# Two-tile transformer forward pass with pooled, hybrid, latent attention and gathered experts

A Trainium2 kernel in raw Bass, and a series of changes to it. Each change is traced through the code, then its result is given.

`order()` builds one list of steps, and every engine walks that list and runs its own handler for each step. TensorE draws PSUM banks from a ring of six with `take`, fills them and raises `full[b]`; ScalarE or VectorE copies a bank out and raises `emptied[b]`, which TensorE awaits before it uses the bank again. The sync queue loads weights into six slots, each guarded by `w_landed` and `w_free`, and the GpSimd queue gathers expert rows into a ring of `row` buffers. `together` spreads the expert steps over the dense steps in proportion to their units. Expert rows are summed by diagonal matmuls into `ybank` or added to `x` by VectorE, with counts such as `chosen`, `dotted`, `weighted`, `summed` and `row_added` between the engines.

## The inputs

The reference program's inputs, by name, type and shape:

~~~text
x: float32 [1, 256, 1024]
c: float32 [1, 1024]
positions: int32 [1, 256]
w_ada: float32 [1, 1024, 6144]
b_ada: float32 [1, 6144]
g_pre_mix: float32 [1, 1024]
g_post_mix: float32 [1, 1024]
g_pre_ffn: float32 [1, 1024]
g_post_ffn: float32 [1, 1024]
w_in: float32 [1, 1024, 2560]
w_pool: float32 [1, 4, 64, 64]
b_pool: float32 [1, 4, 64]
pool_scale: float32 [1, 256]
w_out: float32 [1, 512, 1024]
w_up: float32 [1, 1024, 5632]
conv_w: float32 [1, 3, 2816]
conv_b: float32 [1, 2816]
w_down: float32 [1, 2816, 1024]
positions_2: int32 [1, 256]
attn_norm_2: float32 [2, 1024]
ffn_norm_2: float32 [2, 1024]
final_norm_2: float32 [1024]
hyb_w_in_2: float32 [1, 1024, 2760]
hyb_w_out_2: float32 [1, 1024, 1024]
mla_w_in_2: float32 [1, 1024, 1056]
mla_q_norm_2: float32 [1, 768]
mla_kv_norm_2: float32 [1, 256]
mla_w_uq_2: float32 [1, 768, 1536]
mla_w_ukv_2: float32 [1, 256, 2048]
mla_w_out_2: float32 [1, 1024, 1024]
peer_w_q_2: float32 [2, 1024, 2048]
peer_sub_keys_2: float32 [2, 8, 2, 128, 128]
peer_u_2: float32 [2, 16384, 1024]
peer_v_2: float32 [2, 16384, 1024]
~~~

## The kernel

This version passes the check below. Parts that the changes do not touch are left out, as marked.

~~~python
import numpy as np
import concourse.bass as bass
from concourse import mybir
from collections import deque
from contextlib import ExitStack
F32 = mybir.dt.float32
U32 = mybir.dt.uint32
I32 = mybir.dt.int32
ALU = mybir.AluOpType
ACT = mybir.ActivationFunctionType
AX = mybir.AxisListType
D = 1024
NEG = -1.0e30
LOW = -3.0e38
EPS = 1e-6
D_FF = 2816
NG = 14
NW = 6
NH = 9
NB = 6
C_ID, C_MASK, C_FREQ, C_SGN, C_IOTA, C_END = 0, 128, 1152, 1264, 1376, 1392
PROJ = {
# ... lines 23 to 28 left out
    "muq": (768, [(512 * i, 512) for i in range(3)]),
    "mkv": (256, [(512 * i, 512) for i in range(4)]),
    "mlo": (D, [(0, 512), (512, 512)]),
    "wq": (D, [(512 * i, 512) for i in range(4)]),
}
SPOTS = {0: (0, 512), 512: (1536, 64), 640: (512, 512), 1152: (1664, 64), 1224: (1024, 512), 1736: (1792, 512)}
def by_vector(j):
    return j % 4 == 3
ROUNDS = [(l, tile, hd) for l in range(2) for tile in range(2) for hd in range(8)]
def order():
    steps = []
    def put(*step):
        steps.append(step)
    def ada():
        for i in range(12):
            put("ada", i, 0)
            yield
            if i not in (0, 4):
                put("total", i - 1)
            put("ada", i, 1)
            if i not in (0, 4):
                put("finish", i - 1)
            if i == 3:
                put("total", 3)
                put("finish", 3)
            yield
        put("total", 11)
        put("finish", 11)
        yield
    def projection(name, tiles):
        K, cols = PROJ[name[0]]
        for c in range(len(cols)):
            for k0 in range(0, K // 128, 4):
                for t in tiles:
                    put("mm", name, tiles, c, k0, t)
                    yield 0.85 * min(4, K // 128 - k0)
            for t in tiles:
                put("evac", name, c, t)
    def attention(name, units, cost):
        for u in range(units + 2):
            if u < units:
# ... lines 70 to 75 left out
    def first(t):
        put("norm", f"x{t}")
        yield 3.0
        put("hT", f"x{t}")
        yield 3.0
        yield from projection(("win", t), (t,))
        put("pm", t)
        yield 4.0
        put("aqk", t)
        yield 4.0
        put("py", t)
        yield 3.0
        yield from attention(("a1", t), 4, 6.0 + 3.0 * t)
        put("fold", 0)
        put("cat", t)
        yield 2.0
        yield from projection(("wo", t), (t,))
        put("norm", f"y{t}")
        yield 3.0
        put("add", f"y{t}")
        yield 3.0
        put("norm", f"f{t}")
        yield 3.0
        put("hT", f"f{t}")
        yield 3.0
        for ch in range(12):
            if ch < 11:
                put("upm", ch, t)
            if ch:
                put("up", ch - 1, t)
            yield 8.0
        put("fold", 1)
        yield from projection(("dn", t), (t,))
        put("norm", f"g{t}")
        yield 3.0
        put("add", f"g{t}")
        yield 3.0
# ... lines 113 to 117 left out
        next(mods)
    now = first(0)
    next(now)
    next(mods)
    put("angles")
    for n, _ in enumerate(now):
        if n % 2 or n > 11:
            next(mods, None)
        if n == 27:
            put("late")
    def hybrid(t):
        put("norm", f"h{t}")
        yield 3.0
        put("hT", f"h{t}")
        yield 3.0
        yield from projection(("hyi", t), (t,))
        put("hqk", t)
        yield
        put("index", t)
        yield
        yield from attention(("hy", t), 16, 3.0 + 1.5 * t)
        put("obT", "hy", t)
        yield from projection(("hyo", t), (t,))
    def mla(t):
        put("norm", f"m{t}")
        yield 3.0
        put("hT", f"m{t}")
        yield 3.0
        yield from projection(("mli", t), (t,))
        put("norm", f"m{t}q")
        put("norm", f"m{t}kv")
        put("lin", t)
        yield from projection(("muq", t), (t,))
        yield from projection(("mkv", t), (t,))
        put("mrope", t)
        put("mqk", t)
        yield
        yield from attention(("ml", t), 16, 3.0 + 1.5 * t)
        put("obT", "ml", t)
        yield from projection(("mlo", t), (t,))
    def choose(t, l):
        put("norm", f"c{t}{l}")
        yield 3.0
        put("hT", f"c{t}{l}")
        yield 3.0
        put("keys", t, l)
        def pick(g):
            for part, units in enumerate((3.0, 3.0, 2.5, 2.5, 2.5, 2.5, 0.5)):
                put("pick", t, l, g, part)
                yield units
        picking = iter(())
        for g in range(4):
            for k0 in (0, 4):
                put("mm", ("wq", t, l), (t,), g, k0, t)
                yield 3.4
                for _, units in zip(range(4), picking):
                    yield units
            put("qturn", t, l, g)
            picking = pick(g)
        yield from picking
    experts = []
    waiting = []
    for now, past in zip(ROUNDS + [None], [None] + ROUNDS):
        for j in range(16):
            if now:
                experts.append(waiting + [("u", *now, j)])
                waiting = []
            if past:
                experts.append(waiting + [("v", *past, j)])
                waiting = []
        if now:
            waiting = [("gate", *now)]
    at = [0]
    def upto(n):
        while at[0] < min(n, len(experts)):
            steps.extend(experts[at[0]])
            at[0] += 1
    def pieces(*gens):
        n, found = len(steps), []
        for gen in gens:
            for units in gen:
                found.append((steps[n:], units or 1.0))
                del steps[n:]
            found.append((steps[n:], 0.0))
            del steps[n:]
        return found
    def together(until, dense):
        first, spent, total = at[0], 0.0, sum(units for _, units in dense)
        for part, units in dense:
            steps.extend(part)
            spent += units
            upto(min(until, first + int((until - first) * spent / total)))
        upto(until)
    for _ in hybrid(0):
        pass
    dense = pieces(choose(0, 0))
    n = next(n for n, (part, _) in enumerate(dense) if ("pick", 0, 0, 0, 6) in part)
    for part, _ in dense[:n + 1]:
        steps.extend(part)
    together(16 + 32 * 7, dense[n + 1:] + pieces(first(1), hybrid(1), choose(1, 0)))
    upto(16 + 32 * 8)
    together(16 + 32 * 15, pieces(mla(0), choose(0, 1)))
    upto(16 + 32 * 16)
    together(16 + 32 * 23, pieces(mla(1), choose(1, 1)))
    upto(16 + 32 * 24)
    put("norm", "fin0")
    upto(10 ** 6)
    put("norm", "fin1")
    return steps
class Lane:
    def __init__(self, eng):
        self.e, self.met = eng, {}
    def wait_ge(self, sem, n):
        if self.met.get(id(sem), 0) < n:
            self.met[id(sem)] = n
            self.e.wait_ge(sem, n)
def program(nc, a, out):
    ctx = ExitStack()
    with ctx:
        def sb(name, cols, dt=F32):
            return ctx.enter_context(nc.sbuf_tensor(name, [128, cols], dt))
        def sem(name):
            return ctx.enter_context(nc.semaphore(name))
        PS = ctx.enter_context(nc.psum_tensor("PS", [128, 4096], F32))
# ... lines 242 to 276 left out
        def mask(g, t):
            return consts[:, C_MASK + 256 * g + 128 * (1 - t):C_MASK + 256 * g + 256]
# ... lines 279 to 311 left out
        vproj = [keep[:, 4480:5248], proj[:, 1792:2560]]
        cat = [h[t][:, 0:512] for t in range(2)]
        mixT = [h[t][0:64, 512:1024] for t in range(2)]
        gT = fb[:, 0:2816].rearrange("p (j s) -> p j s", j=22)
        conv = [fb[:, 2816 + 256 * i:3072 + 256 * i] for i in range(4)]
        ybuf = fb[:, 3840:4864]
        upb = [ybuf[:, 512 * i:512 * i + 512] for i in range(2)]
        gbuf = [keep[:, 5248 + 260 * i:5508 + 260 * i].rearrange("p (j s) -> p j s", j=2) for i in range(3)]
        angb = work[:, 0:1120].rearrange("p (b t c) -> p b t c", b=5, t=2)
        pj = work[:, 3072:5632]
        kT6 = keep[:, 0:1536].rearrange("p (b s) -> p b s", b=6)
        vals = keep[:, 1536:2688].rearrange("p (t c) -> p t c", t=2)
        hqT = hTs[:, 0:1536].rearrange("p (b s) -> p b s", b=12)
# ... lines 325 to 338 left out
        def counted(kinds):
            return {s: n for n, s in enumerate((s for s in steps if s[0] in kinds), 1)}
        norm_n = {s[1]: n for s, n in counted(("norm",)).items()}
        h_n = {s[1]: n for n, s in enumerate(
            (s for s in steps if s[0] == "norm" and s[1][0] not in "yg"), 1)}
        x_n = {s[1]: n for s, n in counted(("add",)).items()}
        unit_n = {s[1:]: n for s, n in counted(("score",)).items()}
        chosen_n = {s[1:4]: n for s, n in counted(("pick",)).items() if s[4] == 6}
        chosen_n = {key: n // 7 for key, n in chosen_n.items()}
        dot_n = {s[1:]: n for s, n in counted(("u",)).items()}
        sum_n = {s[1:]: n for n, s in enumerate((s for s in steps if s[0] == "v" and not by_vector(s[4])), 1)}
        add_n = {s[1:]: n for n, s in enumerate((s for s in steps if s[0] == "v" and by_vector(s[4])), 1)}
        round_n = {r: n for n, r in enumerate(ROUNDS, 1)}
        last_of = [("v", l, t, 7, 15) for l, t in ((0, 0), (0, 1), (1, 0), (1, 1))]
        y_n = {(s[1], s[2]): n for n, s in enumerate(last_of, 1)}
        roped_n = {}
        for s in steps:
            if s[0] == "evac" and (s[1][0], s[2]) == ("win", 3) or s[0] == "mrope" or (
# ... lines 357 to 369 left out
        for s in steps:
            if s[0] == "ada":
                loads.append((s, 1))
            elif s[0] == "mm" and s[5] == s[2][0]:
                loads.append((("mm", s[1], s[3], s[4]), 1))
            elif s[0] == "keys":
                loads.append((s, 1))
            elif s[0] == "pm":
                loads.append((s, 4 + s[1]))
            elif s[0] == "upm":
                loads += [((*s, g), 2) for g in range(2)]
        w_at, w_before, tally = {}, {}, [0] * NW
        for n, (key, parts) in enumerate(loads):
            tally[n % NW] += 16 * parts
            w_at[key] = (n % NW, tally[n % NW])
            w_before[key] = loads[n - NW][0] if n >= NW else None
# ... lines 386 to 388 left out
        def norm_small(name):
            at = 32 + 16 * (norm_n[name] % 8)
            return [small[:, at + i:at + i + 1] for i in range(8)]
        def unit_small(name, u):
            at = 160 + 8 * (unit_n[(name, u)] % 16)
            return small[:, at:at + 8]
# ... lines 395 to 424 left out
        def unit_blocks(name, u):
            t = name[1]
            return (t + 1) * (3 if name[0] == "a1" else 1)
        def tensor_engine(eng):
# ... lines 429 to 431 left out
            def take(key, who=None):
                b = taken[0] % NB
                taken[0] += 1
                if filled[b]:
                    pe.wait_ge(emptied[b], filled[b])
                filled[b] += 1
                if who is None:
                    taken[1] += 1
                    who = "act" if taken[1] % taken[2] else "vec"
                use[key] = (b, filled[b], who)
                return b, PS[:, 512 * b:512 * b + 512]
            def ready(key):
                b, n, _ = use[key]
                pe.wait_ge(emptied[b], n)
            def turn(key, srcs, who=None):
                for i0 in range(0, len(srcs), 4):
                    b, ps = take((*key, i0), who)
                    grp = srcs[i0:i0 + 4]
                    c = grp[0].shape[1]
                    for i, s in enumerate(grp):
                        ins = pe.e.transpose(ps[0:c, 128 * i:128 * i + 128], s, ident)
                    ins.then_inc(full[b], 1)
            def start():
                pe.wait_ge(l_first, 32)
                b, ps = take("c", "vec")
                pe.e.transpose(ps[:, 0:8], crow, ident[0:8, 0:8]).then_inc(full[b], 1)
            def columns():
                pe.wait_ge(l_cols, 128)
                b, ps = take("cols", "vec")
                pe.e.transpose(ps[:, 0:112], cw[0:112, :], ident[0:112, 0:112])
                pe.e.transpose(ps[:, 112:176], cw2[0:64, :], ident[0:64, 0:64]).then_inc(full[b], 1)
# ... lines 463 to 472 left out
            def hturn(name, *_):
                t = int(name[1])
                pe.wait_ge(h_ready, h_n[name])
                turn(("hT", name), [h[t][:, 128 * i:128 * i + 128] for i in range(8)],
                     "act" if name[0] == "c" else "vec")
# ... lines 478 to 536 left out
            def aqk(t):
                pe.wait_ge(roped, roped_n[("evac", ("win", t), 3, t)])
                turn(("q", t), [proj[:, 256 + 128 * i:384 + 128 * i] for i in range(6)])
                turn(("k", t), [proj[:, 1024 + 128 * i:1152 + 128 * i] for i in range(6)])
            def py(t):
                s, _ = w_at[("pm", t)]
                wp = wring[0:64, 2048 * s + 1536:2048 * s + 1792]
                ready(("pm", t))
                b, ps = take(("py", t), "vec")
                for g in range(4):
                    ins = pe.e.matmul(ps[:, 64 * g:64 * g + 64], mixT[t][:, 128 * g:128 * g + 128],
                                      wp[:, 64 * g:64 * g + 64], start=True, stop=True)
                ins.then_inc(full[b], 1)
            def score(name, u):
                t, segs, _, _ = unit(name, u)
                if u == 0 and name[0] == "a1":
# ... lines 553 to 564 left out
                for g, (q, k, _, _) in enumerate(segs):
                    b, ps = take(("score", name, u, g), "vec")
                    pe.e.matmul(ps[:, 0:nk], q, k[:, 0:nk], start=True, stop=True).then_inc(full[b], 1)
            def attturn(name, u):
                buf = unit_bufs(name, u)[0]
                pe.wait_ge(exp_done, unit_n[(name, u)])
                turn(("pt", name, u), [buf[:, 128 * i:128 * i + 128] for i in range(unit_blocks(name, u))])
            def value(name, u):
                t, segs, _, _ = unit(name, u)
                nb = unit_blocks(name, u)
# ... lines 575 to 580 left out
                for i in range(nb):
                    ins = pe.e.matmul(ps[:, 0:64], pt[:, i, :], segs[i // (t + 1)][2](i % (t + 1)), start=(i == 0),
                                      stop=(i == nb - 1))
                ins.then_inc(full[b], 1)
            def catturn(t):
                for u in range(4):
                    ready(("value", ("a1", t), u))
                turn(("catT", t), [cat[t][:, 128 * i:128 * i + 128] for i in range(4)])
            def upm(ch, t):
                b, ps = take(("upm", ch, t), "act")
                for i0 in (0, 4):
                    ready(("hT", f"f{t}", i0))
                for g in range(2):
                    key = ("upm", ch, t, g)
                    sl, landed = w_at[key]
                    pe.wait_ge(w_landed[sl], landed)
                    for k in range(4):
                        ins = pe.e.matmul(ps, hTB[:, 4 * g + k, :], slot[sl][:, k, :], start=(g == 0 and k == 0),
                                          stop=(g == 1 and k == 3))
                    if g:
                        ins.then_inc(full[b], 1)
                        w_free[key] = (full[b], use[("upm", ch, t)][1])
                    else:
                        ins.then_inc(w_read, 1)
                        pe.read = pe.read + 1
                        w_free[key] = (w_read, pe.read)
            def up(ch, t):
                ready(("upm", ch, t))
                b, ps = take(("up", ch, t), "vec")
                for i in range(4):
                    ins = pe.e.transpose(ps[:, 128 * i:128 * i + 128], upb[ch % 2][:, 128 * i:128 * i + 128], ident)
                ins.then_inc(full[b], 1)
            def hqk(t):
                taken[2] = 4
                pe.wait_ge(roped, roped_n[("evac", ("hyi", t), 5, t)])
                turn(("hq", t), [pj[:, 128 * i:128 * i + 128] for i in range(12)])
                turn(("hk", t), [pj[:, 1536 + 128 * i:1664 + 128 * i] for i in range(6)])
            def index(t):
# ... lines 619 to 623 left out
                for g in range(8):
                    r = 64 * (g % 2)
                    b, ps = take(("index", t, g), "act")
                    pe.e.matmul(ps[:, 0:nk], hqT[r:r + 64, 4 + g // 2, :], kT6[r:r + 64, 1, 0:nk], start=True,
                                stop=True).then_inc(full[b], 1)
            def obT(name, t):
                ob = work[:, 4608:5632] if name == "hy" else work[:, 3072:4096]
                for u in range(16):
                    ready(("value", (name, t), u))
                turn(("obT", name, t), [ob[:, 128 * i:128 * i + 128] for i in range(8)])
            def linturn(t):
                pe.wait_ge(h_ready, h_n[f"m{t}kv"])
                turn(("lin", t), [lin[:, 128 * i:128 * i + 128] for i in range(8)], "vec")
            def mqk(t):
                pe.wait_ge(roped, roped_n[("mrope", t)])
                turn(("mq", t), [qf[:, 96 * i:96 * i + 96] for i in range(16)])
                turn(("mk", t), [kf[:, i, :] for i in range(16)])
            def keys(t, l):
                s, landed = w_at[("keys", t, l)]
                pe.wait_ge(w_landed[s], landed)
                kv = wring[:, 2048 * s:2048 * s + 2048].rearrange("p (b c) -> p b c", b=16)
                turn(("ky", t, l), [kv[:, i, :] for i in range(16)], "act")
                w_free[("keys", t, l)] = (full[use[("ky", t, l, 12)][0]], use[("ky", t, l, 12)][1])
            def qturn(t, l, g):
                ready(("mm", ("wq", t, l), g, t))
                turn(("cq", t, l, g), [qc[:, 128 * j:128 * j + 128] for j in range(4)], "act")
                ready(("cq", t, l, g, 0))
                ready(("ky", t, l, 4 * g))
                b, ps = take(("pick", t, l, g), "vec")
                for j in range(4):
                    ins = pe.e.matmul(ps[:, 128 * j:128 * j + 128], cqT[:, 4 * g + j, :], kyT[:, 4 * g + j, :],
                                      start=True, stop=True)
                ins.then_inc(full[b], 1)
            def expert(l, t, hd, j):
                if by_vector(j):
                    return
                n = sum_n[(l, t, hd, j)]
                i, landed, _ = ring[("v", l, t, hd, j)]
                if (hd, j) == (0, 0) and y_n[(l, t)] > 1:
                    pe.wait_ge(y_added, y_n[(l, t)] - 1)
                pe.wait_ge(diag_ready, n)
                pe.wait_ge(row_landed[i], landed)
                d = diags[:, 128 * (n % 4):128 * (n % 4) + 128]
                first, last = (hd, j) == (0, 0), (hd, j) == (7, 14)
                pe.e.matmul(ybank[0], d, row[i][:, 0:512], start=first, stop=last)
                pe.e.matmul(ybank[1], d, row[i][:, 512:1024], start=first, stop=last).then_inc(summed, 1)
            does = {"start": start, "columns": columns, "total": total, "hT": hturn, "mm": mm, "pm": pm, "aqk": aqk,
                    "py": py, "score": score, "turn": attturn, "value": value, "cat": catturn, "upm": upm, "up": up, "hqk": hqk,
                    "index": index, "obT": obT, "lin": linturn, "mqk": mqk, "keys": keys, "qturn": qturn, "v": expert}
            for s in steps:
                if s[0] in does:
                    does[s[0]](*s[1:])
        def emptying(lane, me, copy):
            def arrived(key):
                b, n, _ = use[key]
                lane.wait_ge(full[b], n)
                return PS[:, 512 * b:512 * b + 512]
            def freed(key, ins):
                ins.then_inc(emptied[use[key][0]], 1)
                return emptied[use[key][0]], use[key][1]
            def there(key):
                b, n, _ = use[key]
                lane.wait_ge(emptied[b], n)
            def turned(key, n, dst, before=None):
                for i0 in range(0, n, 4):
                    if use[(*key, i0)][2] == me:
                        if before:
                            before()
                        m = min(4, n - i0)
                        d = dst(i0, m)
                        ps = arrived((*key, i0))
                        freed((*key, i0), copy(d, ps[0:d.shape[0], 0:128 * m].rearrange("p (b q) -> p b q", q=128)))
            def hturn(name):
                if name[0] == "c":
                    turned(("hT", name), 8, lambda i0, n: hT[:, i0:i0 + n, :])
            def evac(name, c, t):
                key = ("mm", name, c, t)
                if use[key][2] != me or name[0] in ("hyo", "mlo") or name[0] == "hyi" and c < 6:
# ... lines 702 to 723 left out
                freed(key, copy(dst, ps))
            def pm(t):
                if use[("pm", t)][2] == me:
                    freed(("pm", t), copy(mixT[t], arrived(("pm", t))[0:64, :]))
            def aqk(t):
                turned(("q", t), 6, lambda i0, n: qT[:, i0:i0 + n, :])
                turned(("k", t), 6, lambda i0, n: kT[:, i0:i0 + n, 128 * t:128 * t + 128])
            def attturn(name, u):
                pt, back = unit_bufs(name, u)[2:]
                ptv = pt.rearrange("p (b q) -> p b q", q=128)
                def before():
                    if u >= back:
                        arrived(("value", name, u - back))
                turned(("pt", name, u), unit_blocks(name, u), lambda i0, n: ptv[:, i0:i0 + n, :], before)
            def catturn(t):
                turned(("catT", t), 4, lambda i0, n: hTB[:, i0:i0 + n, :])
            def upm(ch, t):
                if use[("upm", ch, t)][2] == me:
                    ps = arrived(("upm", ch, t))
                    if ch >= 2:
                        arrived(("up", ch - 2, t))
                    freed(("upm", ch, t), copy(upb[ch % 2], ps))
            def hqk(t):
                turned(("hq", t), 12, lambda i0, n: hqT[:, i0:i0 + n, :])
                turned(("hk", t), 6, lambda i0, n: kT6[:, i0:i0 + n, 128 * t:128 * t + 128])
            def obT(name, t):
                turned(("obT", name, t), 8, lambda i0, n: hT[:, i0:i0 + n, :])
            def mqk(t):
                turned(("mq", t), 16, lambda i0, n: mqT[:, i0:i0 + n, :])
                turned(("mk", t), 16, lambda i0, n: mkT[0:96, i0:i0 + n, 128 * t:128 * t + 128])
            does = {"hT": hturn, "evac": evac, "pm": pm, "aqk": aqk, "turn": attturn, "cat": catturn, "upm": upm, "hqk": hqk, "obT": obT, "mqk": mqk}
            return arrived, freed, there, turned, does
        def norm_of(name):
            t = int(name[3] if name[:3] == "fin" else name[1])
            if name[0] in "yg":
                return t, ybuf, D, None, None, h[t]
            if name[2:] == "q":
                return t, lin[:, 0:768], 768, None, lin[:, 0:768], h[t][:, 0:768]
            if name[2:] == "kv":
                return t, lin[:, 768:1024], 256, None, lin[:, 768:1024], h[t][:, 768:1024]
            return t, x[t], D, late[int(name[2])] if name[0] == "c" else late[
                2] if name[:3] == "fin" else None, h[t], h[t]
        def scalar_engine(eng):
            ac = Lane(eng)
            def copy(dst, src):
                return ac.e.activation(dst, src, ACT.Copy)
            arrived, freed, there, turned, does = emptying(ac, "act", copy)
            def start():
                s = small[:, 448:480]
                there("c")
                ac.e.activation(s[:, 0:8], cT8, ACT.Exp, scale=-1.0).then_inc(silu_exp, 1)
# ... lines 775 to 802 left out
            def angles():
                for n, dst in enumerate((ss, cc), 1):
                    ac.wait_ge(angle, n)
                    ac.e.activation(dst, angb[:, 2, :, :], ACT.Sin).then_inc(sin_done, 1)
            def score(name, u):
                t, segs, scale, _ = unit(name, u)
                s = unit_small(name, u)
                p = unit_bufs(name, u)[0][:, 0:128 * unit_blocks(name, u)]
                ac.wait_ge(top_ready, unit_n[(name, u)])
                ac.e.activation(p, p, ACT.Exp, bias=s[:, 4:5], scale=scale, accum_out=s[:, 5:6]).then_inc(exp_done, 1)
            def up(ch, t):
                n = 11 * t + ch
                g = gbuf[ch % 3]
                gp = arrived(("up", ch, t))[:, 0:256].rearrange("p (j s) -> p j s", j=2)
                if n >= 3:
                    ac.wait_ge(conv_done, n - 2)
                if t:
                    ac.e.activation(g[:, :, 0:2], edge[:, ch, :, :], ACT.Copy)
                else:
                    ac.e.activation(edge[:, ch, :, :], gp[:, :, 126:128], ACT.Copy)
                ac.e.activation(g[:, :, 2:130], gp, ACT.Copy).then_inc(gate_out, 1)
                ac.wait_ge(conv_done, n + 1)
                ac.e.activation(conv[ch % 4], conv[ch % 4], ACT.Gelu_apprx_tanh).then_inc(ffn_act, 1)
# ... lines 826 to 833 left out
            def keys(t, l):
                turned(("ky", t, l), 16, lambda i0, n: kyT[:, i0:i0 + n, :])
            def qturn(t, l, g):
                key = ("mm", ("wq", t, l), g, t)
                ps = arrived(key)
                freed(key, copy(qc, ps))
                turned(("cq", t, l, g), 4, lambda i0, n: cqT[:, 4 * g:4 * g + 4, :])
            def pick(t, l, g, part):
                if part == 4:
                    ga = sel_g[:, 128 * t + 32 * g:128 * t + 32 * g + 32]
                    ac.wait_ge(gate_in, chosen_n[(t, l, g)])
                    ac.e.activation(ga, ga, ACT.Exp).then_inc(gate_exp, 1)
            def gate(l, t, hd):
                c0 = 128 * t + 16 * hd
                ac.wait_ge(dotted, 16 * round_n[(l, t, hd)])
                ac.e.activation(acts[:, c0:c0 + 16], acts[:, c0:c0 + 16], ACT.Gelu).then_inc(act_done, 1)
            def expert(l, t, hd, j):
                if by_vector(j):
                    return
                c = 128 * t + 16 * hd + j
                n = sum_n[(l, t, hd, j)]
                d = diags[:, 128 * (n % 4):128 * (n % 4) + 128]
                ac.wait_ge(weighted, round_n[(l, t, hd)])
                if n > 4:
                    ac.wait_ge(summed, n - 4)
                ac.e.activation(d, ident, ACT.Copy, scale=acts[:, c:c + 1]).then_inc(diag_ready, 1)
            own = {"start": start, "norm": norm, "angles": angles, "score": score, "up": up,
                   "index": index, "keys": keys, "qturn": qturn, "pick": pick, "gate": gate, "v": expert}
# ... lines 862 to 867 left out
        def vector_engine(eng):
# ... lines 869 to 871 left out
            def done(ins):
                count[0] += 1
                ins.then_inc(vec, 1)
                return vec, count[0]
            def so_far():
                if count[0]:
                    ve.wait_ge(vec, count[0])
            arrived, freed, there, turned, does = emptying(ve, "vec", lambda d, s: e.tensor_copy(d, s))
            def start():
# ... lines 881 to 889 left out
                e.memset(small[:, 20:22], 1.0).then_inc(ones_ready, 1)
            def columns():
                ps = arrived("cols")
                freed("cols", e.tensor_copy(vecs[:, 0:176], ps[:, 0:176]))
            def by_gain(key, at):
                for i0 in (0, 4):
                    ps = arrived((*key, i0))
                    freed((*key, i0), e.tensor_tensor(
                        hT[:, i0:i0 + 4, :], ps.rearrange("p (b q) -> p b q", q=128),
                        norm_cols[:, at + i0:at + i0 + 4].unsqueeze(2).to_broadcast([128, 4, 128]), ALU.mult))
# ... lines 900 to 913 left out
            def linturn(t):
                by_gain(("lin", t), 16)
# ... lines 916 to 949 left out
            def newton(c):
                ve.wait_ge(*done(e.reciprocal(c[3], c[2])))
                ve.wait_ge(*done(e.tensor_tensor(c[4], c[3], c[3], ALU.mult)))
                ve.wait_ge(*done(e.tensor_tensor(c[5], c[4], c[1], ALU.mult)))
                ve.wait_ge(*done(e.tensor_scalar(c[6], c[5], -0.5, 1.5, ALU.mult, ALU.add)))
                ve.wait_ge(*done(e.tensor_tensor(c[7], c[3], c[6], ALU.mult)))
# ... lines 956 to 976 left out
            def angles():
# ... lines 978 to 986 left out
                MG = 12582912.0
                PI = float(np.nextafter(np.float32(np.pi), np.float32(0)))
# ... lines 989 to 1089 left out
            def attturn(name, u):
                s = unit_small(name, u)
                ve.wait_ge(exp_done, unit_n[(name, u)])
                done(e.reciprocal(s[:, 6:7], s[:, 5:6]))
            def value(name, u):
                t, _, _, dst = unit(name, u)
                s = unit_small(name, u)
                so_far()
                ps = arrived(("value", name, u))
                freed(("value", name, u), e.tensor_scalar(dst, ps[:, 0:64], s[:, 6:7], None, ALU.mult))
# ... lines 1100 to 1107 left out
            def up(ch, t):
                n = 11 * t + ch
                if n == 0:
                    for g in gbuf:
                        done(e.memset(g[:, :, 0:2], 0.0))
                acc_, g = conv[ch % 4], gbuf[ch % 3]
                ve.wait_ge(gate_out, n + 1)
                so_far()
                for j in range(2):
                    jj = 2 * ch + j
                    acc = acc_[:, 128 * j:128 * j + 128]
                    ve.wait_ge(*done(e.tensor_scalar(acc, g[:, j, 2:130], cwT[:, 44 + jj:45 + jj],
                                                     cwT[:, 66 + jj:67 + jj], ALU.mult, ALU.add)))
                    ve.wait_ge(*done(e.scalar_tensor_tensor(acc, g[:, j, 1:129], cwT[:, 22 + jj:23 + jj], acc,
                                                            ALU.mult, ALU.add)))
                    ins = e.scalar_tensor_tensor(acc, g[:, j, 0:128], cwT[:, jj:jj + 1], acc, ALU.mult, ALU.add)
                    if j:
                        ins.then_inc(conv_done, 1)
                    else:
                        done(ins)
                ps = arrived(("up", ch, t))
                ve.wait_ge(ffn_act, n + 1)
                freed(("up", ch, t), e.tensor_tensor(gT[:, 2 * ch:2 * ch + 2, :],
                                                     acc_.rearrange("p (j s) -> p j s", j=2),
                                                     ps[:, 256:512].rearrange("p (j s) -> p j s", j=2), ALU.mult))
# ... lines 1133 to 1253 left out
            def dot(l, t, hd, j):
                i, landed, _ = ring[("u", l, t, hd, j)]
                c = 128 * t + 16 * hd + j
                ve.wait_ge(h_ready, h_n[f"c{t}{l}"])
                ve.wait_ge(row_landed[i], landed)
                e.tensor_tensor_reduce(row[i], row[i], h[t], 1.0, 0.0, ALU.mult, ALU.add,
                                       acts[:, c:c + 1]).then_inc(dotted, 1)
            def gate(l, t, hd):
                c0 = 128 * t + 16 * hd
                ve.wait_ge(act_done, round_n[(l, t, hd)])
                ve.wait_ge(chosen, chosen_n[(t, l, hd // 2)])
                e.tensor_tensor(acts[:, c0:c0 + 16], acts[:, c0:c0 + 16], sel_g[:, c0:c0 + 16],
                                ALU.mult).then_inc(weighted, 1)
            def expert(l, t, hd, j):
                if not by_vector(j):
                    return
                n, (i, landed, _) = add_n[(l, t, hd, j)], ring[("v", l, t, hd, j)]
                c = 128 * t + 16 * hd + j
                ve.wait_ge(weighted, round_n[(l, t, hd)])
                ve.wait_ge(row_landed[i], landed)
                if n > 1:
                    ve.wait_ge(row_added, n - 1)
                e.scalar_tensor_tensor(x[t], row[i], acts[:, c:c + 1], x[t], ALU.mult,
                                       ALU.add).then_inc(row_added, 1)
                if (hd, j) == (7, 15):
                    ve.wait_ge(row_added, n)
                    ve.wait_ge(summed, sum_n[(l, t, 7, 14)])
                    for n in range(2):
                        xn = x[t][:, 512 * n:512 * n + 512]
                        ins = e.tensor_tensor(xn, ybank[n], xn, ALU.add)
                    ins.then_inc(y_added, 1)
# ... lines 1285 to 1294 left out
        def sync_engine(eng):
            sp = Lane(eng)
            def weights(key, parts):
                s, _ = w_at[key]
                if w_before[key]:
                    sp.wait_ge(*w_free[w_before[key]])
                for col, w, r0, nk, c0, n in parts:
                    src = w[r0:r0 + 128 * nk, c0:c0 + n].rearrange("(k p) n -> p k n", p=128)
                    sp.e.dma_start(slot[s][:, 0:nk, col:col + n], src).then_inc(w_landed[s], 16)
            def group(landed, *pairs):
                for dst, src in pairs:
                    sp.e.dma_start(dst, src).then_inc(landed, 16)
            def start():
                group(l_first, (crow, a["c"].rearrange("o (r c) -> (o r) c", c=128)), (ident, a["consts"][:, 0:128]))
            def columns():
                group(l_cols, (cw[0:66, :], a["conv_w"][0].rearrange("t (j c) -> (t j) c", c=128)),
                      (cw[66:88, :], a["conv_b"].rearrange("o (j c) -> (o j) c", c=128)),
# ... lines 1312 to 1316 left out
                      (cw2[56:64, :], a["g_pre_ffn"].rearrange("o (j c) -> (o j) c", c=128)))
            def ada(i, g):
                weights(("ada", i, g), [(0, a["w_ada"][0], 512 * g, 4, 512 * i, 512)])
                if (i, g) == (1, 1):
                    group(l_x, (x[0], a["x"][0, 0:128, :]), (x[1], a["x"][0, 128:256, :]))
                if (i, g) == (4, 0):
                    group(l_tabs, (consts[:, 128:C_END], a["consts"][:, 128:C_END]), (ipos[:, :], a["pos"]))
                    group(l_gates, *((gates[n], a["b_ada"][0, D * m:D * (m + 1)].partition_broadcast(128))
                                     for n, m in ((0, 2), (1, 5))),
                          *((post[n], a[w][0].partition_broadcast(128)) for n, w in ((0, "g_post_mix"), (1, "g_post_ffn"))))
            def pm(t):
                s, _ = w_at[("pm", t)]
                if w_before[("pm", t)]:
                    sp.wait_ge(*w_free[w_before[("pm", t)]])
                band = a["pool_band"].rearrange("p (s g t) -> p s g t", s=2, g=4)
                at = wring[:, 2048 * s:2048 * s + 2048]
                for si in range(t + 1):
                    sp.e.dma_start(at[:, 512 * si:512 * si + 512].rearrange("p (g t) -> p g t", g=4),
                                   band[:, si, :, 128 * t:128 * t + 128]).then_inc(w_landed[s], 16)
                sp.e.dma_start(at[:, 1024:1280], a["b_pool"][0].rearrange("g c -> (g c)").partition_broadcast(128)
                               ).then_inc(w_landed[s], 16)
                sp.e.dma_start(at[:, 1280:1536], a["pool_scale"][0].partition_broadcast(128)).then_inc(w_landed[s], 16)
                sp.e.dma_start(at[0:64, 1536:1792].rearrange("p (g c) -> p g c", g=4),
                               a["w_pool"][0].rearrange("g c d -> c g d")).then_inc(w_landed[s], 16)
            def mm(name, tiles, c, k0, t):
                if t != tiles[0]:
                    return
                K, cols = PROJ[name[0]]
                w = {"win": "w_in", "wo": "w_out", "dn": "w_down", "hyi": "hyb_w_in_2", "hyo": "hyb_w_out_2", "mli": "mla_w_in_2",
                     "muq": "mla_w_uq_2", "mkv": "mla_w_ukv_2", "mlo": "mla_w_out_2", "wq": "peer_w_q_2"}[name[0]]
                l = name[2] if name[0] == "wq" else 0
                weights(("mm", name, c, k0), [(0, a[w][l], 128 * k0, min(4, K // 128 - k0), *cols[c])])
            def upm(ch, t):
                for g in range(2):
                    weights(("upm", ch, t, g), [(0, a["w_up"][0], 512 * g, 4, 256 * ch, 256),
                                               (256, a["w_up"][0], 512 * g, 4, D_FF + 256 * ch, 256)])
            def late_rows():
                group(l_ffn0, (late[0], a["ffn_norm_2"][0].partition_broadcast(128)))
            def add(name):
                if name == "g1":
                    sp.wait_ge(x_ready, x_n["g1"])
                    group(l_late, (late[1], a["ffn_norm_2"][1].partition_broadcast(128)),
                          (late[2], a["final_norm_2"].partition_broadcast(128)))
            def keys(t, l):
                s, _ = w_at[("keys", t, l)]
                sp.wait_ge(*w_free[w_before[("keys", t, l)]])
                kv = wring[:, 2048 * s:2048 * s + 2048].rearrange("p (b c) -> p b c", b=16)
                sp.e.dma_start(kv, a["peer_sub_keys_2"][l].rearrange("h t n c -> n (h t) c")).then_inc(w_landed[s], 16)
            def norm(name):
                if name[:3] == "fin":
                    t = int(name[3])
                    sp.wait_ge(h_ready, h_n[name])
                    sp.e.dma_start(out[0, 128 * t:128 * t + 128, :], h[t]).then_inc(stored, 16)
            does = {"start": start, "columns": columns, "ada": ada, "pm": pm, "mm": mm, "upm": upm, "late": late_rows,
                    "add": add, "keys": keys, "norm": norm}
            for s in steps:
                if s[0] in does:
                    does[s[0]](*s[1:])
            sp.wait_ge(stored, 32)
        def gpsimd_engine(eng):
            gp = Lane(eng)
            def gather(kind, table, l, t, hd, j):
                i, _, before = ring[(kind, l, t, hd, j)]
                c = 128 * t + 16 * hd + j
                if before is None and i >= NH:
                    gp.wait_ge(x_ready, x_n["g1"])
                elif before is not None:
                    if before[0] == "u":
                        gp.wait_ge(dotted, dot_n[before[1:]])
                    elif by_vector(before[4]):
                        gp.wait_ge(row_added, add_n[before[1:]])
                    else:
                        gp.wait_ge(summed, sum_n[before[1:]])
                gp.wait_ge(chosen, chosen_n[(t, l, hd // 2)])
                gp.e.indirect_dma_start(out=row[i], out_offset=None, in_=table,
                                        in_offset=bass.IndirectOffsetOnAxis(ap=sel_idx[:, c:c + 1], axis=0)
# ... lines 1393 to 1427 left out
_INS = ["x", "c", "positions", "w_ada", "b_ada", "g_pre_mix", "g_post_mix", "g_pre_ffn", "g_post_ffn", "w_in",
# ... lines 1429 to 1432 left out
def kernel(**inputs):
# ... lines 1434 to 1441 left out
    for name, value in given.items():
        v = np.ascontiguousarray(value)
        arrays[f"in_{name}_dram"] = v
        args[name] = nc.dram_tensor(f"in_{name}_dram", v.shape, _mybir.dt.from_np(v.dtype),
                                    kind="ExternalInput").ap()
    out = nc.dram_tensor("out_0_dram", (1, 256, 1024), _mybir.dt.float32, kind="ExternalOutput").ap()
# ... lines 1448 to 1451 left out
~~~

## The check

Each version is built for the chip and then run in the instruction-level simulator with its race detector on. The run must end, and the outputs must be finite and agree with the reference within bounds. A version can fail by a data race (a PSUM bank conflict among them), a semaphore race, a deadlock, NaN or inf, wrong values, a read of memory that it has not written, or a refusal by the build. The simulator fills memory that was never written with NaN and refuses most reads of bytes that still belong to an earlier tile.

## Change 1, to the kernel above

~~~diff
--- before.py
+++ after.py
@@ -315,7 +315,6 @@
         gT = fb[:, 0:2816].rearrange("p (j s) -> p j s", j=22)
         conv = [fb[:, 2816 + 256 * i:3072 + 256 * i] for i in range(4)]
         ybuf = fb[:, 3840:4864]
-        upb = [ybuf[:, 512 * i:512 * i + 512] for i in range(2)]
         gbuf = [keep[:, 5248 + 260 * i:5508 + 260 * i].rearrange("p (j s) -> p j s", j=2) for i in range(3)]
         angb = work[:, 0:1120].rearrange("p (b t c) -> p b t c", b=5, t=2)
         pj = work[:, 3072:5632]
@@ -376,7 +375,7 @@
                 loads.append((s, 1))
             elif s[0] == "pm":
                 loads.append((s, 4 + s[1]))
-            elif s[0] == "upm":
+            elif s[0] == "up":
                 loads += [((*s, g), 2) for g in range(2)]
         w_at, w_before, tally = {}, {}, [0] * NW
         for n, (key, parts) in enumerate(loads):
@@ -586,30 +585,21 @@
                 for u in range(4):
                     ready(("value", ("a1", t), u))
                 turn(("catT", t), [cat[t][:, 128 * i:128 * i + 128] for i in range(4)])
-            def upm(ch, t):
-                b, ps = take(("upm", ch, t), "act")
+            def up(ch, t):
+                b, ps = take(("up", ch, t), "vec")
                 for i0 in (0, 4):
                     ready(("hT", f"f{t}", i0))
+                for off in (0, 256):
+                    for j in range(2):
+                        for k in range(8):
+                            s, landed = w_at[("up", ch, t, k // 4)]
+                            pe.wait_ge(w_landed[s], landed)
+                            ins = pe.e.matmul(ps[:, off + 128 * j:off + 128 * j + 128],
+                                              slot[s][:, k % 4, off + 128 * j:off + 128 * j + 128], hTB[:, k, :],
+                                              start=(k == 0), stop=(k == 7))
+                ins.then_inc(full[b], 1)
                 for g in range(2):
-                    key = ("upm", ch, t, g)
-                    sl, landed = w_at[key]
-                    pe.wait_ge(w_landed[sl], landed)
-                    for k in range(4):
-                        ins = pe.e.matmul(ps, hTB[:, 4 * g + k, :], slot[sl][:, k, :], start=(g == 0 and k == 0),
-                                          stop=(g == 1 and k == 3))
-                    if g:
-                        ins.then_inc(full[b], 1)
-                        w_free[key] = (full[b], use[("upm", ch, t)][1])
-                    else:
-                        ins.then_inc(w_read, 1)
-                        pe.read = pe.read + 1
-                        w_free[key] = (w_read, pe.read)
-            def up(ch, t):
-                ready(("upm", ch, t))
-                b, ps = take(("up", ch, t), "vec")
-                for i in range(4):
-                    ins = pe.e.transpose(ps[:, 128 * i:128 * i + 128], upb[ch % 2][:, 128 * i:128 * i + 128], ident)
-                ins.then_inc(full[b], 1)
+                    w_free[("up", ch, t, g)] = (full[b], use[("up", ch, t)][1])
             def hqk(t):
                 taken[2] = 4
                 pe.wait_ge(roped, roped_n[("evac", ("hyi", t), 5, t)])
@@ -668,7 +658,7 @@
                 pe.e.matmul(ybank[0], d, row[i][:, 0:512], start=first, stop=last)
                 pe.e.matmul(ybank[1], d, row[i][:, 512:1024], start=first, stop=last).then_inc(summed, 1)
             does = {"start": start, "columns": columns, "total": total, "hT": hturn, "mm": mm, "pm": pm, "aqk": aqk,
-                    "py": py, "score": score, "turn": attturn, "value": value, "cat": catturn, "upm": upm, "up": up, "hqk": hqk,
+                    "py": py, "score": score, "turn": attturn, "value": value, "cat": catturn, "up": up, "hqk": hqk,
                     "index": index, "obT": obT, "lin": linturn, "mqk": mqk, "keys": keys, "qturn": qturn, "v": expert}
             for s in steps:
                 if s[0] in does:
@@ -737,12 +727,6 @@
                 turned(("pt", name, u), unit_blocks(name, u), lambda i0, n: ptv[:, i0:i0 + n, :], before)
             def catturn(t):
                 turned(("catT", t), 4, lambda i0, n: hTB[:, i0:i0 + n, :])
-            def upm(ch, t):
-                if use[("upm", ch, t)][2] == me:
-                    ps = arrived(("upm", ch, t))
-                    if ch >= 2:
-                        arrived(("up", ch - 2, t))
-                    freed(("upm", ch, t), copy(upb[ch % 2], ps))
             def hqk(t):
                 turned(("hq", t), 12, lambda i0, n: hqT[:, i0:i0 + n, :])
                 turned(("hk", t), 6, lambda i0, n: kT6[:, i0:i0 + n, 128 * t:128 * t + 128])
@@ -751,7 +735,7 @@
             def mqk(t):
                 turned(("mq", t), 16, lambda i0, n: mqT[:, i0:i0 + n, :])
                 turned(("mk", t), 16, lambda i0, n: mkT[0:96, i0:i0 + n, 128 * t:128 * t + 128])
-            does = {"hT": hturn, "evac": evac, "pm": pm, "aqk": aqk, "turn": attturn, "cat": catturn, "upm": upm, "hqk": hqk, "obT": obT, "mqk": mqk}
+            does = {"hT": hturn, "evac": evac, "pm": pm, "aqk": aqk, "turn": attturn, "cat": catturn, "hqk": hqk, "obT": obT, "mqk": mqk}
             return arrived, freed, there, turned, does
         def norm_of(name):
             t = int(name[3] if name[:3] == "fin" else name[1])
@@ -1346,9 +1330,9 @@
                      "muq": "mla_w_uq_2", "mkv": "mla_w_ukv_2", "mlo": "mla_w_out_2", "wq": "peer_w_q_2"}[name[0]]
                 l = name[2] if name[0] == "wq" else 0
                 weights(("mm", name, c, k0), [(0, a[w][l], 128 * k0, min(4, K // 128 - k0), *cols[c])])
-            def upm(ch, t):
+            def up(ch, t):
                 for g in range(2):
-                    weights(("upm", ch, t, g), [(0, a["w_up"][0], 512 * g, 4, 256 * ch, 256),
+                    weights(("up", ch, t, g), [(0, a["w_up"][0], 512 * g, 4, 256 * ch, 256),
                                                (256, a["w_up"][0], 512 * g, 4, D_FF + 256 * ch, 256)])
             def late_rows():
                 group(l_ffn0, (late[0], a["ffn_norm_2"][0].partition_broadcast(128)))
@@ -1367,7 +1351,7 @@
                     t = int(name[3])
                     sp.wait_ge(h_ready, h_n[name])
                     sp.e.dma_start(out[0, 128 * t:128 * t + 128, :], h[t]).then_inc(stored, 16)
-            does = {"start": start, "columns": columns, "ada": ada, "pm": pm, "mm": mm, "upm": upm, "late": late_rows,
+            does = {"start": start, "columns": columns, "ada": ada, "pm": pm, "mm": mm, "up": up, "late": late_rows,
                     "add": add, "keys": keys, "norm": norm}
             for s in steps:
                 if s[0] in does:
~~~

The change computes the up projection already transposed, with weights stationary and `hTB` moving, dropping the `upm` handlers, `upb` and the transposes. Two things are to be checked: whether the four accumulation groups sharing one bank of `ps` each keep their sums under their `start` flags, and whether `w_at`, `w_before` and `w_free`, now keyed by `up`, release each weight slot only after its last read.

Each `(off, j)` group issues its eight `k` before the next group begins and writes its own 128 columns of `ps`. By the Trainium skill's PSUM page, a starting matmul clears the written bits of the whole bank, on the 32-partition quadrants that it writes, but no data. When a later group clears them, the earlier group has no matmul left to add, and `k` 1 to 7 find the bits that their own `k` 0 set. All four sums stay. Weights as the stationary operand put channels on partitions, gate in 0:256 and up in 256:512, as `up` on ScalarE and VectorE reads them.

`loads` gives each `up` step two entries of 2 parts, and sync's `up` issues two DMAs for each `g`: 32 increments, the tally awaited on `w_landed[s]`. Both slots are read until the fourth group. `full[b]` is raised by the thirty-second matmul, and the TensorE page of the skill has matmuls complete in program order. `w_free` for both keys is that count, so `weights` refills a slot only after its last read. The remaining `upm` steps find no handler and no load.

Verdict: it passes the check.

Result: the version passed the check.

## Change 2, on top of change 1

~~~diff
--- before.py
+++ after.py
@@ -98,11 +98,8 @@
         yield 3.0
         put("hT", f"f{t}")
         yield 3.0
-        for ch in range(12):
-            if ch < 11:
-                put("upm", ch, t)
-            if ch:
-                put("up", ch - 1, t)
+        for ch in range(11):
+            put("up", ch, t)
             yield 8.0
         put("fold", 1)
         yield from projection(("dn", t), (t,))
~~~

The change removes the leftover `upm` steps and emits `up` for the eleven chunks in a plain loop, so `first` yields one time fewer. Two things are to be checked: whether every `total` and `finish` drawn from `mods` still precedes the step of `first(0)` that needs its result, and whether the shifted pace in `together` keeps each expert step behind the `pick` that raises `chosen` for it.

`ada()` yields 25 times, and `finish` 11 comes on draw 25. The yields of `first(0)` before its up loop are untouched, so everything drawn ahead of `hT` of `f0` keeps its place. Behind that loop stand `fold` 1 and then `add` of `g0`, which use the second gate. Draws come at six odd `n` up to 11 and at every later `n`. Fifteen yields past `n` 11 ahead of the up loop and its eleven `up` yields precede `fold` 1, which makes 32 draws at least. `mods` is empty before its last results are used.

`first(1)` shrinks from 96 to 88 units in its up loop, inside the first `together`. The 63.1 units left of `choose(0, 0)` still lead that list, and part 6 of groups 1, 2 and 3 falls at 23.3, 46.6 and 63.1 units. The total exceeds 250, so these are at most 10, 19 and 26 %. The first entries that need them are 48, 112 and 176 of 240, or 20, 47 and 73 %. Tile 1's rounds start at entry 240, after `choose(1, 0)`. Each expert step stays behind its `pick`.

Verdict: it passes the check.

Result: the version passed the check.

## Change 3, on top of change 2

~~~diff
--- before.py
+++ after.py
@@ -43,16 +43,18 @@
         for i in range(12):
             put("ada", i, 0)
             yield
+            put("ada", i, 1)
             if i not in (0, 4):
                 put("total", i - 1)
-            put("ada", i, 1)
-            if i not in (0, 4):
-                put("finish", i - 1)
+            if i not in (0, 1, 4, 5):
+                put("finish", i - 2)
             if i == 3:
                 put("total", 3)
+                put("finish", 2)
                 put("finish", 3)
             yield
         put("total", 11)
+        put("finish", 10)
         put("finish", 11)
         yield
     def projection(name, tiles):
@@ -118,9 +120,11 @@
     next(mods)
     put("angles")
     for n, _ in enumerate(now):
-        if n % 2 or n > 11:
+        if n % 2 and n < 36 or n in (26, 28, 30, 32, 34):
             next(mods, None)
-        if n == 27:
+        if n == 36:
+            for _ in mods:
+                pass
             put("late")
     def hybrid(t):
         put("norm", f"h{t}")
~~~

The change moves `total` after both halves of the next `ada`, delays most `finish` steps by an iteration, and spaces `mods` more widely until a drain at `n == 36`. Two things are to be checked: whether the partial sums read by `total` for `i - 1` survive both halves of `ada` for `i`, and whether each `finish` precedes the step of `first(0)`, such as `hT` of `f0`, using its result.

Both halves of `ada` for `i` load the same columns `512 * i`, rows `512 * g`, and so feed one sum. `ada` half 0 of `i` already stood before `total` of `i - 1` in the version it starts from, and half 1 joins the sum of half 0. The step order gives `total` no new writer of its input.

For indices 4 to 9, `total` k comes on draw 2k + 4 and `finish` k on draw 2k + 6. Draws now fall on odd `n` until 26, so four yields of `first(0)` lie between the filling of a bank and its release. Behind the `total` drawn with `pm` stand `aqk` with four takes, `py` with one, and pass 0 of `a1`, whose `score` takes three. The sixth take is in that `score` and returns to the bank of `total`.

TensorE waits there on `emptied[b]`, which `finish` raises on VectorE. VectorE stands in the same `score`, waiting for `full[b]` of the take that TensorE cannot make, and `finish` lies behind it. `hT` of `f0`, which the thinner draws also put ahead of `finish` 9, is never reached.

Verdict: it deadlocks.

Result: the version deadlocked.

~~~text
DeadlockException: Deadlock detected!
simulate(): machine quiescent with 40 timeline(s) still parked — deadlock:
  core 0 I-11090: parked on SemWait { wait: SyncWait { sync_type: semaphore, id: 153, ant_name: Some("chosen"), wait_mode: sem_ge_imm, wait_value: Some(1), wait_reg: None }, receive_overhead_ns: 8 }
  core 0 I-15269: parked on SemWait { wait: SyncWait { sync_type: semaphore, id: 142, ant_name: Some("ada_read"), wait_mode: sem_ge_imm, wait_value: Some(16), wait_reg: None }, receive_overhead_ns: 0 }
  core 0 I-15783: parked on DeviceAcquire { device: Engine { engine: DVE, component: WAIT_STAGE }, role: OTHER, parts: DeviceParts { mask: 65535, mode: 0 } }
  core 0 I-182: parked on DeviceAcquire { device: Engine { engine: PE, component: WAIT_STAGE }, role: OTHER, parts: DeviceParts { mask: 65535, mode: 0 } }
[cut]
~~~

## Change 4, on top of change 2

~~~diff
--- before.py
+++ after.py
@@ -43,16 +43,18 @@
         for i in range(12):
             put("ada", i, 0)
             yield
+            put("ada", i, 1)
             if i not in (0, 4):
                 put("total", i - 1)
-            put("ada", i, 1)
-            if i not in (0, 4):
-                put("finish", i - 1)
+            if i not in (0, 1, 4, 5):
+                put("finish", i - 2)
             if i == 3:
                 put("total", 3)
+                put("finish", 2)
                 put("finish", 3)
             yield
         put("total", 11)
+        put("finish", 10)
         put("finish", 11)
         yield
     def projection(name, tiles):
~~~

The change moves most `total` steps after both halves of the following `ada` and delays most `finish` steps by one iteration, keeping the existing pacing of `mods`. Two things are to be checked: whether the partial sums that `total` reads for `i - 1` survive both halves of `ada` for `i`, and whether the bank filled by a `total` can await its later `finish` without a `take` blocking on `emptied` forever.

Half `g` of `ada` loads rows `512 * g` of columns `512 * i`, so the two halves of `i` add to one sum. Half 0 of `i` preceded `total` of `i - 1` already in the version it starts from, so that sum lies apart from the one `total` reads. Half 1 of `i` joins half 0 and brings no new writer to `total`'s input.

For indices 4 to 9, `total` k comes on draw 2k + 4 and `finish` k on draw 2k + 6. Past `n` 11 every yield of `first(0)` draws once, so two yields lie between. Behind the `total` drawn with `py` these are passes 0 and 1 of `a1`. `unit` gives `a1` three segments, and `score` takes a bank for each: six takes, the sixth in pass 1. With `NB = 6` it returns to the bank that `total` filled.

TensorE waits there for `emptied[b]`, which only `finish` raises. `finish` runs on VectorE behind pass 1's `score`, and VectorE waits in that `score` for `full[b]` of the very take TensorE is held at. Each waits for the other, and `chosen` never leaves zero.

Verdict: it deadlocks.

Result: the version deadlocked.

~~~text
DeadlockException: Deadlock detected!
simulate(): machine quiescent with 28 timeline(s) still parked — deadlock:
  core 0 I-11090: parked on SemWait { wait: SyncWait { sync_type: semaphore, id: 153, ant_name: Some("chosen"), wait_mode: sem_ge_imm, wait_value: Some(1), wait_reg: None }, receive_overhead_ns: 8 }
  core 0 I-15273: parked on SemWait { wait: SyncWait { sync_type: semaphore, id: 142, ant_name: Some("ada_read"), wait_mode: sem_ge_imm, wait_value: Some(18), wait_reg: None }, receive_overhead_ns: 0 }
  core 0 I-15788: parked on DeviceAcquire { device: Engine { engine: DVE, component: WAIT_STAGE }, role: OTHER, parts: DeviceParts { mask: 65535, mode: 0 } }
  core 0 I-15789: parked on DeviceAcquire { device: Engine { engine: DVE, component: WAIT_STAGE }, role: OTHER, parts: DeviceParts { mask: 65535, mode: 0 } }
[cut]
~~~
